# A change to a kernel

A Trainium2 kernel in raw Bass. Each change is traced through the code before it is run; then its result is given, and at the end why.

## The inputs

From the reference program:

~~~python
D_MODEL = 1024
BATCH = 1
SEQ = 256
DEPTH = 1
GRID_W = 64
CTX_LEN = 256
MLSTM_HEADS = 4
MLSTM_DH = 128
MLSTM_W = MLSTM_HEADS * MLSTM_DH
MLSTM_CHUNK = 64
QK_CONV = 3
N_GATES = 4 * MLSTM_HEADS
ATTN_HEADS = 8
KV_HEADS = 2
ATTN_DH = 64
ATTN_W = ATTN_HEADS * ATTN_DH
KV_W = KV_HEADS * ATTN_DH
GQA_GROUP = ATTN_HEADS // KV_HEADS
WINDOW = 128
ATTN_BLOCK = 128
ROPE_BASE = 10000.0
ROPE_AXIS_PAIRS = ATTN_DH // 4
MIX_W = MLSTM_W + ATTN_W
IN_SPLITS = (2 * MLSTM_W, 3 * MLSTM_W, 4 * MLSTM_W, 4 * MLSTM_W + N_GATES,
             4 * MLSTM_W + N_GATES + ATTN_W, 4 * MLSTM_W + N_GATES + ATTN_W + KV_W)
IN_COLS = 4 * MLSTM_W + N_GATES + ATTN_W + 2 * KV_W
D_FF = 2816
FFN_CONV = 3
EPS = 1e-6
DEPTH_2 = 2
N_EVEN = (DEPTH_2 + 1) // 2
N_ODD = DEPTH_2 // 2
CHUNK = 128
Q_BLOCK = 128
RET_HEADS = 8
RET_DK = 64
RET_DV = 64
RET_WIDTH = RET_HEADS * RET_DV
SSD_HEADS = 8
SSD_HEADDIM = 64
SSD_INNER = SSD_HEADS * SSD_HEADDIM
SSD_GROUPS = 2
SSD_STATE = 128
SSD_CONV = 5
def setup_inputs(seed=0):
    out = dict(first_inputs(seed))
    for name, value in second_inputs(seed + 1).items():
        if name != "x":
            out[name + "_2"] = value
    return out
def setup_inputs(seed=0):
    import zlib
    import numpy as np
    out = dict(_drawn_inputs(seed))
    spreads = {}
    factors = {'norm_mix': 8.0,
     'norm_ffn': 6.684,
     'qk_conv_b': 43.503,
     'mlstm_norm': 8.0,
     'attn_sink': 8.0,
     'ffn_conv_b': 8.0,
     'ssd_conv_b_2': 6.353,
     'ssd_d_2': 8.0,
     'ssd_norm_w_2': 7.917,
     'ret_gn_w_2': 8.0,
     'mla_q_norm_w_2': 8.0,
     'mla_kv_norm_w_2': 8.0,
     'final_norm_w_2': 7.741}
    for name, (base, spread) in spreads.items():
        noise = np.random.default_rng([zlib.crc32(name.encode()), seed]).standard_normal(out[name].shape)
        drawn = base * np.exp(spread * noise) if base else spread * noise
        out[name] = jnp.asarray(drawn.astype(out[name].dtype))
    for name, factor in factors.items():
        out[name] = (out[name] * factor).astype(out[name].dtype)
    return out
~~~

## The kernel

This version passes the check below. Parts that the changes do not touch are left out, as marked.

~~~python
from contextlib import ExitStack
import numpy as np
import concourse.bass as bass
from concourse import mybir
from concourse.alu_op_type import AluOpType as ALU
ACT = mybir.ActivationFunctionType
F32 = mybir.dt.float32
F32R = mybir.dt.float32r
AX_X = mybir.AxisListType.X
P = 128
D = 1024
KD = D // P
CTX = LAT = 256
TOK = CTX + LAT
TT = TOK // P
L0, L1 = CTX, TOK
# ... lines 17 to 24 left out
ROUND = 6
ARENA = KF * 2 * TOK
AHEAD = 2
# ... lines 28 to 30 left out
LH, LN, LR, LV = 16, 64, 32, 64
LQ = LN + LR
# ... lines 33 to 37 left out
    after = np.where(s <= t, 0.0, NEG)
# ... lines 39 to 59 left out
def packed(parts):
    at, n = {}, 0
    for name, a in parts.items():
        at[name] = (n, n + a.shape[1])
# ... lines 64 to 68 left out
    def __init__(self, name, units, width, steps=1, takes=1, parts=1):
        self.name, self.units, self.width = name, units, width
        self.steps, self.takes, self.parts = steps, takes, parts
# ... lines 72 to 82 left out
def weight_phases():
# ... lines 84 to 109 left out
    unit = step = taken = 0
    ada = 16
    for f in out:
# ... lines 113 to 115 left out
        f.first_unit, f.first_step, f.first_taken = unit, step, taken
        unit += f.units
        step += f.units * f.steps
        taken += f.products
# ... lines 120 to 123 left out
        self.engine, self.sem, self.n, self.moving = engine, sem, 0, 0
    def then(self, instruction):
        self.n += 1
        instruction.then_inc(self.sem, 1)
        self.engine.wait_ge(self.sem, self.moving + self.n)
def unit_rounds(engine, start, stop, body, chain=None, links=0, size=ROUND):
    rounds, left = divmod(stop - start, size)
    if rounds > 1:
        n0 = chain.n if chain else 0
        with engine.Fori(0, rounds) as r:
            if chain:
                chain.moving = r * links
            for j in range(start, start + size):
                body(r * size + j, j, r)
        if chain:
            assert chain.n == n0 + links, chain.n - n0
            chain.moving, chain.n = 0, n0 + rounds * links
    else:
        for u in range(start, start + rounds * size):
            body(u, u, 0)
    for u in range(start + rounds * size, stop):
        body(u, u, 0)
def build(nc, dram, small_at, tables_at, layers=3):
    ph = weight_phases()
    run = [n for n in ph]
    if layers < 3:
        run = run[:run.index("in1" if layers == 1 else "cq")]
    with ExitStack() as stack:
# ... lines 152 to 170 left out
        with nc.sbuf_tensor("arena", [P, ARENA], F32) as arena:
            pass
        with (nc.sbuf_tensor("hidden_hi", [P, KF, TOK], F32R) as hidden_hi,
              nc.sbuf_tensor("hidden_lo", [P, KF, TOK], F32R) as hidden_lo):
            pass
        stack.enter_context(nc.sbuf_tensor("arena_end", [P, ARENA], F32))
        with nc.sbuf_tensor("scratch", [P, 2 * KD * TOK], F32) as scratch:
            pass
        with (nc.sbuf_tensor("cq_hi", [P, 6, LAT], F32R) as cq_hi,
              nc.sbuf_tensor("cq_lo", [P, 6, LAT], F32R) as cq_lo,
              nc.sbuf_tensor("ckv_hi", [P, 2, TOK], F32R) as ckv_hi,
              nc.sbuf_tensor("ckv_lo", [P, 2, TOK], F32R) as ckv_lo):
# ... lines 183 to 185 left out
        bank = [stack.enter_context(nc.psum_tensor(f"bank{i}", [P, 512], F32)) for i in range(6)]
        products = stack.enter_context(nc.psum_tensor("products", [P, 1024], F32))
        bank += [products[:, 0:512], products[:, 512:1024]]
        def S(name, *dims):
            a, b = small_at[name]
            v = small[:, a:b]
            if dims:
                return v.rearrange("p (a b) -> p a b", a=dims[0])
            return v
        def tables(layer):
            at = tables_at[layer]
            start = ARENA - max(b for _, b in at.values())
            def C(name, a=None):
                v = arena[:, start + at[name][0]:start + at[name][1]]
                return v.rearrange("p (a b) -> p a b", a=a) if a else v
            return C, arena[:, start:]
        (C0, room0), (C1, room1), (C2, room2) = (tables(i) for i in range(3))
        ident, ones = fixed[:, 0:P], fixed[:, P:2 * P]
        class Carve:
            def __init__(self, tensor, at=0, limit=ARENA):
                self.tensor, self.at, self.limit = tensor, at, limit
            def __call__(self, *dims):
                n = int(np.prod(dims))
                v = self.tensor[:, self.at:self.at + n]
                self.at += n
                assert self.at <= self.limit, self.at
                if len(dims) == 2:
                    return v.rearrange("p (a b) -> p a b", a=dims[0])
                if len(dims) == 3:
                    return v.rearrange("p (a b c) -> p a b c", a=dims[0], b=dims[1])
                return v
# ... lines 217 to 222 left out
        c = Carve(arena, 0, limit(0))
# ... lines 224 to 226 left out
        att0 = attention_memory(Carve(arena, c.at, limit(0)))
# ... lines 228 to 232 left out
        den_a, den_e, hid = c(512), c(512), c(512)
        hm, sq_m, sig = c(MH, LAT), c(MH, LAT), c(MH, LAT)
        c = Carve(scratch)
        ex, prob_m = c(2, TT, LAT), [c(2 * TT, LAT), c(2 * TT, LAT)]
        c = Carve(arena, 0, limit(1))
        t1 = c(24, TOK)
        vr, y1 = c(TT, 512), c(8, TOK)
# ... lines 240 to 249 stand in the diff
        log_r, nega = c(16), c(16)
        c = Carve(arena, 0, limit(2))
        qh, kh, vl = c(LH, LAT), c(LH, TOK), c(TT, 1024)
        att2 = attention_memory(Carve(arena, c.at, limit(2)))
        cq, ckv, kpe = c(6, LAT), c(2, TOK), c(TOK)
        kswap = c(2, 2 * LAT)
        sq_l = c(2, TOK)
        def cq_sq(i):
            return scratch[:, 5632 + i * LAT:5632 + (i + 1) * LAT]
        names = [
            "small_in", "fixed_in", "x_in", "ctx2_in", "tables_in", "out_done",
            "rounded", "split", "steps", "taken",
            "cond_in", "cond_ready", "ada_sum", "ada_used",
            "squared", "added", "sums_in", "sum_ready", "std_ready", "h_work", "h_round", "h_split",
            "x_ready", "y_ready",
            "vector_order", "scalar_order",
            "conv_act", "lf_in", "lf_exp", "lf_ready", "cum_ready", "cum_taken", "rows_ready",
            "rows_taken", "ml_bcast", "ml_s", "ml_arg", "ml_e", "ml_p", "ml_num", "ml_h", "ml_sq",
# ... lines 268 to 274 stand in the diff
        s = {n: sem(n) for n in names}
        full = [sem(f"slot_full{i}") for i in range(SLOTS)]
        ada_full = [sem(f"ada_full{i}") for i in range(SLOTS)]
        all_units = [(ph[n], u) for n in run for u in range(ph[n].units)]
        def loaded(engine, f, j, r):
            g = f.first_unit + j
            engine.wait_ge(full[g % SLOTS], r * (16 * ROUND // SLOTS) + 16 * (g // SLOTS + 1))
        def raw_slot(f, j):
# ... lines 283 to 286 left out
        def source(f, j, r):
            if f.parts == 1:
# ... lines 289 to 297 left out
        def _(sp):
            sp.dma_start(small[:, :], dram["small"]).then_inc(s["small_in"], 16)
            def load(g):
                f, u = all_units[g]
                if g >= SLOTS:
                    f0, u0 = all_units[g - SLOTS]
                    sp.wait_ge(s["split"], f0.first_unit + u0 + 1)
# ... lines 305 to 307 left out
            def load_ada(k, more=0):
                if k >= SLOTS:
                    sp.wait_ge(s["ada_used"], more + (k - SLOTS + 1))
                sp.dma_start(ada_w[:, k % SLOTS, :], dram[f"ada{k // 48}"][more + k % 48])\
                  .then_inc(ada_full[k % SLOTS], 16)
            def load_carried(f, j, r):
                if j % f.every == 0:
                    for q in range(f.number):
                        load_ada(f.first_ada + j // f.every * f.number + q, r * (ROUND // f.every * f.number))
            def load_in_phase(f):
                def body(u, j, r):
                    sp.wait_ge(s["split"], r * f.round + (f.first_unit + j - SLOTS + 1))
                    sp.dma_start(raw_slot(f, j), source(f, j, r)).then_inc(full[(f.first_unit + j) % SLOTS], 16)
                    load_carried(f, j - SLOTS, r)
                return body
# ... lines 323 to 331 left out
            for name in run:
                f = ph[name]
# ... lines 334 to 336 left out
                for u in range(min(f.units, SLOTS)):
                    load(g + u)
                    if g + u == 2:
                        sp.dma_start(room0, dram["table0"]).then_inc(s["tables_in"], 16)
                if f.units > SLOTS:
                    unit_rounds(sp, SLOTS, f.units, load_in_phase(f), size=f.round)
                g += f.units
            sp.wait_ge(s["x_ready"], 2 if layers == 3 else 1)
            if layers == 2:
                sp.wait_ge(s["taken"], ph["cq"].first_taken)
# ... lines 347 to 349 left out
        def _(pe):
            norms = [0]
            h_ready = [0]
            def room(t, r=0, per_round=0):
                if t >= BANKS:
                    pe.wait_ge(s["taken"], r * per_round + (t - BANKS + 1))
# ... lines 356 to 370 left out
            def linear(name, t0, t1, K=KD, hi=None, lo=None, M=P, gate=None):
                f = ph[name]
                hi, lo = (h_hi, h_lo) if hi is None else (hi, lo)
                n, parts = t1 - t0, f.parts
                def body(u, j, r):
                    pe.wait_ge(s["split"], r * f.round + (f.first_unit + j + 1))
                    k0, k1 = f.tiles(j) if parts > 1 else (0, K)
                    w_h, w_l = (part_slot(x, f, j, k1 - k0) for x in (w_hi, w_lo))
                    t = f.first_taken + j // parts
                    if j % parts == 0:
                        room(t, r, f.round // parts)
                    for k in range(k0, k1):
                        if gate and u is j and j < parts:
# ... lines 384 to 386 left out
                    last.then_inc(s["steps"], 1)
                if gate:
                    for u in range(parts):
                        body(u, u, 0)
                    unit_rounds(pe, parts, f.units, body, size=f.round)
                else:
                    unit_rounds(pe, 0, f.units, body, size=f.round)
            def token_linear(name, K=KD, hi=None, lo=None, gate=None):
# ... lines 395 to 398 left out
                for u in range(0, f.units, pair):
                    pe.wait_ge(s["split"], f.first_unit + u + pair)
# ... lines 401 to 411 left out
                    for i in range(TT):
# ... lines 413 to 422 left out
                        last.then_inc(s["steps"], 1)
            def cumulate(src, off, heads, b, C):
                for d in range(2):
                    order = (0, 1, 2, 3) if d == 0 else (1, 0, 3, 2)
                    for n, i in enumerate(order):
                        col = (d * TT + i) * heads
                        out = b[:, col:col + heads]
                        for e in range(n):
                            pe.matmul(out, ones, src[:, order[e], off[d]:off[d] + heads],
                                      start=(e == 0), stop=False)
                        last = pe.matmul(out, C("upto" if d == 0 else "since"),
                                         src[:, i, off[d]:off[d] + heads], start=(n == 0), stop=True)
                return last
            def mlstm():
# ... lines 437 to 449 left out
                def before(h):
                    pick = ident[0:MH, h:h + 1].to_broadcast([MH, P])
# ... lines 452 to 520 left out
            def mixer1():
                def ret_scores(h):
                    t, p0, b = h // 2, 64 * (h % 2), 3 * (h % 2)
                    if h >= 2:
                        pe.wait_ge(s["rt_p"], h - 1)
# ... lines 526 to 532 left out
                    last.then_inc(s["rt_s"], 1)
                def weighted(h, v, ready, taken, out, done):
                    t, p0 = h // 2, 64 * (h % 2)
                    pe.wait_ge(ready, h + 1)
                    if t >= 2 and h % 2 == 0:
                        pe.wait_ge(taken, t - 1)
                    b = bank[out + t % 2]
                    for i in range(TT):
                        lat = i >= 2
                        last = pe.matmul(b[p0:p0 + 64, L0 if lat else 0:L1], v[:, i, h * 64:(h + 1) * 64],
                                         pr[:, 2, (i - 2) * LAT:(i - 1) * LAT] if lat else pr[:, i, :],
                                         start=(i == 0), stop=(i == TT - 1))
                    last.then_inc(done, 1)
                pe.wait_ge(s["rope_ready"], 2)
                ret_scores(0)
                for h in range(RH):
                    if h + 1 < RH:
                        ret_scores(h + 1)
                    weighted(h, vr, s["rt_p"], s["rt_y"], 6, s["rt_o"])
                for r in range(2):
                    for i in range(4):
                        if r == 0:
                            pe.wait_ge(s["rt_y"], 4)
                        else:
                            pe.wait_ge(s["gn_in"], i + 1)
                        src = y1[:, i, :] if r == 0 else y_sq[:, i, :]
                        pe.matmul(bank[i][:, :], C1("half_mean"), src, start=True, stop=True)\
                          .then_inc(s["gn_sum"], 1)
                for i in range(TT):
                    pe.wait_ge(s["conv_act"], 8 + 8)
# ... lines 563 to 568 left out
                cumulate(la, (0, 8), RH, bank[7], C1).then_inc(s["cum_ready"], 1)
# ... lines 570 to 588 left out
                def spread(h):
                    pick = ident[0:RH, h:h + 1].to_broadcast([RH, P])
# ... lines 591 to 630 left out
            pe.wait_ge(s["rope_ready"], 1)
# ... lines 632 to 648 left out
            linear("out1", 0, TOK, gate=next_h())
# ... lines 650 to 660 left out
            f = ph["uk"]
            for u in range(f.units):
                pe.wait_ge(s["split"], f.first_unit + u + 1)
                w_h, w_l = (part_slot(x, f, u, 2) for x in (w_hi, w_lo))
                for i in range(4):
                    t = f.first_taken + 4 * u + i
# ... lines 667 to 670 left out
                    last.then_inc(s["steps"], 1)
            token_linear("uv", K=2, hi=ckv_hi, lo=ckv_lo)
            pe.wait_ge(s["taken"], ph["out2"].first_taken)
# ... lines 674 to 681 left out
        def _(act):
            chain = Chain(act, s["scalar_order"])
            norms = [0]
            h_count = [0]
            rounded = [0]
            def round_next():
                q = rounded[0]
                rounded[0] += 1
                f, u = all_units[q]
                loaded(act, f, u, 0)
                if q >= SLOTS:
# ... lines 693 to 699 stand in the diff
                    q = f.first_unit + u + AHEAD
                    if q < len(all_units) and (more or u + AHEAD < f.units) and rounded[0] <= q:
                        round_next()
                    if job:
                        job(u, u, 0)
                def body(u, j, r):
                    w = j + AHEAD
                    loaded(act, f, w, r)
                    act.wait_ge(s["steps"], r * ROUND + (f.first_step + w - SLOTS + 1))
# ... lines 709 to 719 stand in the diff
                        alone(u)
            def square(k, t0, t1):
                if k > SLOTS:
                    act.wait_ge(s["added"], norms[0] * (KD - 1) + k - 3)
                dst = work[:, k % 3, t0:t1] if k else sq_sum[:, t0:t1]
                act.activation(dst, X[:, k, t0:t1], ACT.Square).then_inc(s["squared"], 1)
            def squares(t0, t1):
# ... lines 727 to 733 left out
            def round_h(src, t0, t1):
                for k in range(KD):
                    act.wait_ge(s["h_work"], h_count[0] + k + 1)
                    act.activation(h_hi[:, k, t0:t1], src(k)[:, t0:t1], ACT.Copy).then_inc(s["h_round"], 1)
# ... lines 738 to 740 left out
            def softplus_part(ready, x):
                act.wait_ge(s["lf_in"], ready)
                chain.then(act.activation(x, x, ACT.Exp))
                act.activation(x, x, ACT.Ln, bias=1.0).then_inc(s["lf_exp"], 1)
            def attention(m, a0, heads, scale, sinks):
                def exps(a):
# ... lines 747 to 749 left out
                    src = m["masked"][a % 3] if sinks else score_bank(a)[:, :]
                    e = act.activation(m["prob"][a % 3], src, ACT.Exp, bias=m["nmax"][:, a:a + 1],
                                       scale=scale, accum_out=m["total"][:, a:a + 1])
                    if sinks:
                        e = act.activation(m["esink"][:, a:a + 1], S("sink")[:, a // 2:a // 2 + 1],
                                           ACT.Exp, bias=m["nmax"][:, a:a + 1])
                    e.then_inc(s["att_e"], 1)
                def keep(a):
# ... lines 758 to 766 left out
                for a in range(2 * heads):
                    keep(a)
                    if a + 2 < 2 * heads:
                        exps(a + 2)
            def out_and_squares(name, t0, t1):
                f = ph[name]
                def job(u, j, r):
                    act.wait_ge(s["taken"], f.first_taken + u + 1)
                    square(u, t0, t1)
                phase(name, job)
            def down_and_squares(name, t0, t1, more):
                f = ph[name]
                def job(u, j, r):
                    if u % 3 == 2:
                        act.wait_ge(s["taken"], f.first_taken + u // 3 + 1)
                        square(u // 3, t0, t1)
                phase(name, job, more)
            def silu_gates(n, t0, t1):
                f = ph[f"up{n}"]
                def job(u, j, r):
                    if j % 2 == 0:
                        act.wait_ge(s["steps"], r * ROUND + (f.first_step + j + 1))
                        act.wait_ge(s["hid_done"], r * (ROUND // 2) + (KF * n + j // 2 + 1))
                        act.activation(work[:, (j // 2) % 3, t0:t1], bank_of(f.first_taken + j)[:, 0:t1 - t0],
                                       ACT.Silu).then_inc(s["up_act"], 1)
                phase(f"up{n}", job)
            def silu_cond(n):
                act.wait_ge(s["cond_in"], 16 * (n + 1))
                act.activation(cond[:, :, :], cond[:, :, :], ACT.Silu).then_inc(s["cond_ready"], 1)
# ... lines 796 to 803 left out
            phase("va_gates")
            phase("vm")
            def conv_silu(name, dst, first, n):
                f = ph[name]
                def job(u, j, r):
                    act.wait_ge(s["taken"], f.first_taken + u + 1)
                    act.activation(dst[:, u, :], conv[:, (first + u) % 2, 0:n], ACT.Silu)\
                       .then_inc(s["conv_act"], 1)
                phase(name, job)
            conv_silu("km", km, 0, TOK)
            conv_silu("qm", qm, 4, LAT)
            phase("ka")
            phase("qa")
            phase("om")
            softplus_part(1, gtmp)
            for h in range(MH):
# ... lines 820 to 822 left out
                for d in range(2):
                    for i in range(TT):
                        src = narg[:, d, 0, :] if i < 2 else narg[:, d, i - 1, :]
                        last = act.activation(ex[:, d, i, :], src, ACT.Exp, bias=g_bias[:, d, i, h:h + 1])
# ... lines 827 to 840 left out
            def gelu(u, j, r):
                if j % 2 == 0:
                    act.wait_ge(s["up_conv"], r * (ROUND // 2) + (j // 2 + 1))
# ... lines 844 to 846 left out
            phase("up0", gelu)
            down_and_squares("down0", L0, L1, False)
            rms_std(L0, L1)
            if layers == 1:
                return
            act.wait_ge(s["x_ready"], 1)
            act.dma_start(room1, dram["table1"]).then_inc(s["tables_in"], 16)
            act.wait_ge(s["ctx2_in"], 16)
            squares(0, TOK)
            rms_std(0, TOK)
# ... lines 857 to 871 stand in the diff
                    act.wait_ge(s["rt_p"], h)
                act.activation(ea[:, 0:2, 0:LAT], ea[:, 2, :].rearrange("p (a b) -> p a b", a=2), ACT.Exp)
                for d, dst in ((0, ea), (1, eb)):
                    last = act.activation(dst[:, 0:2, L0:L1], C1("far_f" if d == 0 else "far_b", 2), ACT.Exp,
                                          scale=log_r[:, d * RH + h:d * RH + h + 1])
                last.then_inc(s["rt_e"], 1)
            for i in range(4):
# ... lines 879 to 881 left out
            for i in range(4):
                act.activation(t1[:, 8 + i, :], t1[:, 8 + i, :], ACT.Silu)
                last = act.activation(t1[:, 12 + i, :], t1[:, 12 + i, :], ACT.Silu)
# ... lines 885 to 899 left out
            round_h(lambda k: y1[:, k, :], 0, TOK)
            out_and_squares("out1", 0, TOK)
# ... lines 902 to 907 left out
            act.dma_start(room2, dram["table2"]).then_inc(s["tables_in"], 16)
# ... lines 909 to 912 left out
            phase("cq")
            phase("ckv")
            phase("kpe")
# ... lines 916 to 923 left out
            act.activation(kh[LN:LQ, :, :], kpe[LN:LQ, :].unsqueeze(1).to_broadcast([LR, LH, TOK]),
                           ACT.Copy).then_inc(s["kpe_done"], 1)
            phase("uq")
            phase("uk")
            phase("uv")
# ... lines 929 to 936 left out
        def _(pool):
            done = [0]
            h_count = [0]
            def low_next():
                q = done[0]
                done[0] += 1
                f, u = all_units[q]
                pool.wait_ge(s["rounded"], q + 1)
                pool.tensor_tensor(part_slot(w_lo, f, u), raw_slot(f, u), part_slot(w_hi, f, u).bitcast(F32),
                                   ALU.subtract).then_inc(s["split"], 1)
            def lows(*names):
                for name in names:
                    f = ph[name]
                    start = AHEAD if name == names[0] else 0
                    if f.units - start >= 2 * f.round:
                        def body(u, j, r, f=f):
                            pool.wait_ge(s["rounded"], r * f.round + (f.first_unit + j + 1))
                            pool.tensor_tensor(part_slot(w_lo, f, j), raw_slot(f, j),
                                               part_slot(w_hi, f, j).bitcast(F32),
                                               ALU.subtract).then_inc(s["split"], 1)
                        unit_rounds(pool, start, f.units, body, size=f.round)
                        done[0] += f.units - start
                    else:
                        while done[0] < f.first_unit + f.units:
                            low_next()
            def low_h(src, t0, t1):
                for k in range(KD):
                    pool.wait_ge(s["h_round"], h_count[0] + k + 1)
                    pool.tensor_tensor(h_lo[:, k, t0:t1], src(k)[:, t0:t1], h_hi[:, k, t0:t1].bitcast(F32),
# ... lines 966 to 976 left out
            lows("va_gates", "vm", "km", "qm", "ka", "qa", "om", "out0")
            two()
            low_h(work_tile, L0, L1)
            lows("up0", "down0")
            if layers == 1:
                return
            two()
# ... lines 984 to 997 stand in the diff
            low_h(work_tile, 0, TOK)
            lows("up1", "down1")
            if layers == 2:
                return
            two()
            low_h(work_tile, 0, TOK)
            lows("cq", "ckv", "kpe", "uq", "uk", "uv", "out2")
# ... lines 1005 to 1008 left out
        def _(dve):
            chain = Chain(dve, s["vector_order"])
            then = chain.then
# ... lines 1012 to 1017 left out
            def product_in(f, j, r=0):
                dve.wait_ge(s["steps"], r * (ROUND * f.steps) + (f.first_step + j + 1))
            layer = [0]
            def ada_unit(k, r=0, each=0):
                dve.wait_ge(ada_full[k % SLOTS], r * (16 * each // SLOTS) + 16 * (k // SLOTS + 1))
                for m in range(2):
                    if k or m:
                        dve.wait_ge(s["ada_sum"], r * (2 * each) + (2 * k + m))
                    dve.tensor_tensor_reduce(products[:, :], ada_w[:, k % SLOTS, :], cond[:, m, :], 1.0, 0.0,
                                             ALU.mult, ALU.add, ada_sums[:, k % SLOTS, m:m + 1]).then_inc(s["ada_sum"], 1)
# ... lines 1028 to 1030 left out
            def carried(f, j, r=0):
                if f.name == "up0" and j == 0:
                    dve.wait_ge(s["cond_ready"], 2)
                if j % f.every == 0:
                    for q in range(f.number):
                        ada_unit(f.first_ada + j // f.every * f.number + q, r, ROUND // f.every * f.number)
            def add_bias(a, b):
# ... lines 1038 to 1040 left out
                then(dve.tensor_tensor(m, m, S(f"b_ada{n}")[:, a:b].unsqueeze(2).to_broadcast([P, b - a, 2]),
                                       ALU.add))
            def norm_gain(which):
                n = layer[0]
                sc = mod[:, n % 2, 24 * which + 8:24 * which + 16, :]
                if n == 0:
                    g = S("norm_mix" if which == 0 else "norm_ffn").unsqueeze(2).to_broadcast([P, KD, 2])
                    then(dve.scalar_tensor_tensor(out=gain[:, which, :, :], in0=sc, scalar=1.0, in1=g,
                                                  op0=ALU.add, op1=ALU.mult))
                else:
                    then(dve.tensor_scalar(gain[:, which, :, :], sc, 1.0, None, ALU.add))
            def add_square(k, t0, t1):
# ... lines 1053 to 1056 left out
                dve.tensor_tensor(sq_sum[:, t0:t1], sq_sum[:, t0:t1], work[:, k % 3, t0:t1], ALU.add)\
# ... lines 1058 to 1068 left out
            def norm(which, both):
# ... lines 1070 to 1072 left out
                for k in range(KD):
# ... lines 1074 to 1077 left out
                    for a, b, m in ([(0, L0, 1)] if both else []) + [(L0, L1, 0)]:
                        last = dve.tensor_scalar(w[:, a:b], w[:, a:b], gain[:, which, k, m:m + 1],
                                                 mod[:, layer[0] % 2, 24 * which + k, m:m + 1], ALU.mult, ALU.add)
                    last.then_inc(s["h_work"], 1)
                h_count[0] += KD
            def final_norm(name):
                inverse_rms(L0, L1)
                for k in range(KD):
                    x = X[:, k, L0:L1]
# ... lines 1087 to 1093 stand in the diff
                    for i in range(takes):
# ... lines 1095 to 1101 stand in the diff
                half = len(taps) // 2
                d, x = (v.rearrange("p (a b) -> p a b", a=segs) for v in (dst, src))
                w = d.shape[2]
                then(dve.tensor_scalar(dst, src, taps[half], bias, ALU.mult, ALU.add))
                last = None
                for n, tap in enumerate(taps):
                    o = n - half
                    if o == 0:
                        continue
                    if last is not None:
                        then(last)
                    lo, hi = max(0, -o), w - max(0, o)
                    last = dve.scalar_tensor_tensor(out=d[:, :, lo:hi], in0=x[:, :, lo + o:hi + o],
                                                    scalar=tap, in1=d[:, :, lo:hi], op0=ALU.mult, op1=ALU.add)
                return last
# ... lines 1117 to 1124 left out
            def mlstm():
# ... lines 1126 to 1142 left out
                dve.tensor_tensor(rows[0:MH, 2:4, :], rows[0:MH, 0:2, :],
                                  bank[2][0:MH, :].rearrange("p (a b) -> p a b", a=2), ALU.add)\
                   .then_inc(s["rows_taken"], 1)
                def arguments(h):
# ... lines 1147 to 1149 left out
                    for d in range(2):
                        m = bank[0][:, d * LAT:(d + 1) * LAT]
                        dve.tensor_scalar(narg[:, d, 0, :], m, -1.0, None, ALU.mult)
                        last = dve.scalar_tensor_tensor(
                            out=narg[:, d, 1:3, :], in0=m.unsqueeze(1).to_broadcast([P, 2, LAT]), scalar=-1.0,
                            in1=C0("after" if d == 0 else "before", 2), op0=ALU.mult, op1=ALU.add)
# ... lines 1156 to 1168 left out
                def ratio(h):
# ... lines 1170 to 1176 left out
                    dve.tensor_tensor(hm[:, h, :], hid[:, 0:LAT], hid[:, LAT:2 * LAT], ALU.add)\
# ... lines 1178 to 1190 left out
                for h in range(MH):
                    last = dve.scalar_tensor_tensor(out=hm[:, h, :], in0=hm[:, h, :],
                                                    scalar=S("mlstm_norm")[:, h:h + 1], in1=sig[:, h, :],
# ... lines 1194 to 1199 left out
            def attention(m, a0, heads, scale, sinks, tile0):
                if sinks:
                    then(dve.tensor_scalar(m["nsink"], S("sink"), -1.0, None, ALU.mult))
                def peaks(a):
                    h, t = divmod(a, 2)
                    dve.wait_ge(s["att_s"], a0 + a + 1)
                    if sinks:
                        if a >= 3:
                            dve.wait_ge(s["att_e"], a0 + a - 2)
                        then(dve.tensor_tensor_reduce(m["masked"][a % 3], score_bank(a)[:, :],
                                                      C0("window", 2)[:, t, :], 1.0, -3e38, ALU.add, ALU.max,
# ... lines 1211 to 1217 left out
                def divide(a):
                    dve.wait_ge(s["att_e"], a0 + a + 1)
                    one = m["total"][:, a:a + 1]
                    if sinks:
                        then(dve.tensor_tensor(one, one, m["esink"][:, a:a + 1], ALU.add))
# ... lines 1223 to 1241 left out
            def residual(name, chunk, both):
                f = ph[name]
                units = f.parts
                t0 = 0 if both else L0
                for k in range(KD):
                    product_in(f, units * (k + 1) - 1)
                    b = bank_of(f.first_taken + k)
                    for a, e, m in ([(0, L0, 1)] if both else []) + [(L0, L1, 0)]:
                        last = dve.scalar_tensor_tensor(out=X[:, k, a:e], in0=b[:, a - t0:e - t0],
                                                        scalar=mod[:, layer[0] % 2, 8 * chunk + k, m:m + 1],
                                                        in1=X[:, k, a:e], op0=ALU.mult, op1=ALU.add)
                    last.then_inc(s["taken"], 1)
# ... lines 1254 to 1261 left out
            def gated(f, j, r, t0, t1):
                i = r * (ROUND // 2) + j // 2
                product_in(f, j, r)
                w = work[:, (j // 2) % 3, t0:t1]
                dve.tensor_tensor(w, w, bank_of(f.first_taken + j)[:, 0:t1 - t0], ALU.mult).then_inc(s["taken"], 2)
                dve.wait_ge(s["taken"], r * ROUND + (f.first_taken + j + 1))
                hidden(i, w, t0, t1)
            def ffn0():
                norm(1, False)
                dve.nop().then_inc(s["hid_done"], 3)
                w, b = S("ffn_conv_w", 3), S("ffn_conv_b")
                f = ph["up0"]
                def unit(u, j, r):
                    i = r * (ROUND // 2) + j // 2
                    if j % 2 == 0:
                        product_in(f, j, r)
                        dve.wait_ge(s["hid_done"], r * (ROUND // 2) + (j // 2 + 1))
                        conv_taps(work[:, (j // 2) % 3, L0:L1], bank_of(f.first_taken + j)[:, 0:LAT],
                                  [w[:, q, bass.ds(i, 1)] for q in range(3)], b[:, bass.ds(i, 1)], 1)\
                            .then_inc(s["up_conv"], 1)
                    else:
                        dve.wait_ge(s["up_act"], r * (ROUND // 2) + (j // 2 + 1))
                        gated(f, j, r, L0, L1)
                    carried(f, j, r)
                unit_rounds(dve, 0, f.units, unit, chain, 9)
                residual("down0", 5, False)
            def swiglu(n, both):
                t0 = 0 if both else L0
                norm(1, both)
                f = ph[f"up{n}"]
                def unit(u, j, r):
                    if j % 2:
                        dve.wait_ge(s["up_act"], r * (ROUND // 2) + (KF * n + j // 2 + 1))
                        gated(f, j, r, t0, L1)
                    carried(f, j, r)
                unit_rounds(dve, 0, f.units, unit, chain, 3)
                residual(f"down{n}", 5, both)
# ... lines 1299 to 1306 stand in the diff
                minus_abs(dtmp[:, 0, :], lg)
                dve.wait_ge(s["lf_exp"], 2)
                then(dve.scalar_tensor_tensor(out=log_r, in0=lg, scalar=0.0, in1=dtmp[:, 0, :], op0=ALU.min,
                                              op1=ALU.subtract))
                minus_abs(dtmp, dt)
                dve.wait_ge(s["lf_exp"], 4)
                then(dve.scalar_tensor_tensor(out=dt, in0=dt, scalar=0.0, in1=dtmp, op0=ALU.max, op1=ALU.add))
# ... lines 1314 to 1332 stand in the diff
                        dve.wait_ge(s["rt_e"], h)
                    rf, rb = log_r[:, h:h + 1], log_r[:, RH + h:RH + h + 1]
                    arg = ea[:, 2, :]
                    then(dve.tensor_scalar(arg, C1("dist_b"), rb, None, ALU.mult))
                    dve.scalar_tensor_tensor(out=arg, in0=C1("dist_f"), scalar=rf, in1=arg, op0=ALU.mult,
                                             op1=ALU.add).then_inc(s["rt_arg"], 1)
                    dve.wait_ge(s["rt_e"], h + 1)
                    then(dve.tensor_tensor(ea[:, 0:2, L0:L1], ea[:, 0:2, L0:L1], eb[:, 0:2, L0:L1], ALU.add))
                    dve.wait_ge(s["rt_s"], h + 1)
                    if h:
                        dve.wait_ge(s["rt_o"], h)
                    sb0 = 3 * (h % 2)
                    for i in range(2):
                        dve.scalar_tensor_tensor(out=pr[:, i, :], in0=bank[sb0 + i][:, :], scalar=0.125,
                                                 in1=ea[:, i, :], op0=ALU.mult, op1=ALU.mult)
                    dve.scalar_tensor_tensor(
                        out=pr[:, 2, :].rearrange("p (a b) -> p a b", a=2),
                        in0=bank[sb0 + 2][:, :].rearrange("p (a b) -> p a b", a=2), scalar=0.125,
                        in1=ea[:, 0:2, 0:LAT], op0=ALU.mult, op1=ALU.mult).then_inc(s["rt_p"], 1)
                    if h % 2 and h > 1:
                        dve.wait_ge(s["rt_o"], h - 1)
                        copy(y1[:, h // 2 - 1, :], bank[6 + (h // 2 - 1) % 2][:, :]).then_inc(s["rt_y"], 1)
                dve.wait_ge(s["rt_o"], RH)
                copy(y1[:, 3, :], bank[7][:, :]).then_inc(s["rt_y"], 1)
                dve.wait_ge(s["rt_y"], 4)
                for i in range(4):
                    dve.wait_ge(s["gn_sum"], i + 1)
                    then(dve.tensor_tensor(y1[:, i, :], y1[:, i, :], bank[i][:, :], ALU.subtract))
                    dve.tensor_tensor(y_sq[:, i, :], y1[:, i, :], y1[:, i, :], ALU.mult).then_inc(s["gn_in"], 1)
                dve.wait_ge(s["gn_std"], 1)
                then(dve.reciprocal(y_sq, y_sq))
                for i in range(4):
                    last = dve.scalar_tensor_tensor(out=y_sq[:, i, :], in0=y_sq[:, i, :],
                                                    scalar=S("gn_w")[:, i:i + 1], in1=y1[:, i, :],
# ... lines 1367 to 1369 left out
                dve.tensor_tensor(y1[:, 0:4, :], y_sq, t1[:, 8:12, :], ALU.mult).then_inc(s["gn_done"], 1)
# ... lines 1371 to 1378 left out
                def parts(v, i):
                    return v[:, i, :] if i < 2 else v[:, 2, (i - 2) * LAT:(i - 1) * LAT]
                for h in range(RH):
                    for d, e in ((0, ea), (1, eb)):
                        dve.wait_ge(s["sd_b"], 2 * h + d + 1)
                        g = bank[3 + d][:, :]
                        mask = C1("after" if d == 0 else "before", 2)
                        gl = g[:, L0:L1].unsqueeze(1).to_broadcast([P, 2, LAT])
                        gc = g[:, 0:L0].unsqueeze(1).to_broadcast([P, 2, LAT])
                        dve.tensor_tensor(e[:, 0:2, 0:L0], gc, mask, ALU.add)
                        copy(e[:, 0:2, L0:L1], gl)
                        dve.tensor_tensor(e[:, 2, :].rearrange("p (a b) -> p a b", a=2), gl, mask, ALU.add)\
                           .then_inc(s["sd_arg"], 1)
                    dve.wait_ge(s["sd_e"], 2 * h + 1)
                    for i in range(TT):
                        last = dve.tensor_scalar(parts(ea, i), parts(ea, i), dt[:, i, h:h + 1], None, ALU.mult)
                    then(last)
                    dve.wait_ge(s["sd_e"], 2 * h + 2)
                    for i in range(TT):
                        last = dve.scalar_tensor_tensor(out=parts(eb, i), in0=parts(eb, i),
                                                        scalar=dt[:, i, RH + h:RH + h + 1], in1=parts(ea, i),
                                                        op0=ALU.mult, op1=ALU.add)
# ... lines 1401 to 1404 left out
                    for i in range(3):
                        last = dve.tensor_tensor(pr[:, i, :], eb[:, i, :], bank[i][:, :], ALU.mult)
                    last.then_inc(s["sd_p"], 1)
                    dve.wait_ge(s["sd_p"], h + 1)
                    if h % 2 and h > 1:
                        dve.wait_ge(s["sd_o"], h - 1)
                        copy(y1[:, 4 + h // 2 - 1, :], bank[5 + (h // 2 - 1) % 2][:, :]).then_inc(s["sd_y"], 1)
                dve.wait_ge(s["sd_o"], RH)
                copy(y1[:, 7, :], bank[6][:, :]).then_inc(s["sd_y"], 1)
                dve.wait_ge(s["sd_y"], 4)
                for i in range(4):
                    y = y1[:, 4 + i, :]
                    then(dve.scalar_tensor_tensor(out=y, in0=t1[:, 16 + i, :], scalar=S("ssd_d")[:, i:i + 1],
                                                  in1=y, op0=ALU.mult, op1=ALU.add))
# ... lines 1419 to 1424 left out
                for i in range(4):
                    y = y1[:, 4 + i, :]
                    dve.scalar_tensor_tensor(out=y, in0=y, scalar=S("ssd_norm")[:, i:i + 1],
                                             in1=std[:, :], op0=ALU.mult, op1=ALU.mult).then_inc(s["h_work"], 1)
                h_count[0] += KD
            def mixer2():
                each_product("cq", lambda p, b: copy(cq[:, p, :], b[:, 0:LAT]))
                each_product("ckv", lambda p, b: copy(ckv[:, p, :], b[:, :]))
                each_product("kpe", lambda p, b: copy(kpe[LN:LQ, :], b[LN:LQ, :]))
                taken("uq")
# ... lines 1435 to 1440 left out
                for i in range(6):
                    last = dve.scalar_tensor_tensor(out=cq[:, i, :], in0=cq[:, i, :], scalar=S("q_norm")[:, i:i + 1],
# ... lines 1443 to 1449 left out
                for i in range(2):
                    last = dve.scalar_tensor_tensor(out=ckv[:, i, :], in0=ckv[:, i, :],
                                                    scalar=S("kv_norm")[:, i:i + 1], in1=std[:, :],
# ... lines 1453 to 1456 left out
                dve.wait_ge(s["tables_in"], 48)
                cs, sn = (C2(x)[LN:LQ, :] for x in ("cos", "sin"))
# ... lines 1459 to 1495 left out
            w, cb = S("qk_conv_w", 3), S("qk_conv_b")
            for name, before, first, n in (("km", 0, MH, TOK), ("qm", MH, 0, LAT)):
                def convolve(p, b, before=before, first=first, n=n):
                    if before + p >= 2:
                        dve.wait_ge(s["conv_act"], before + p - 1)
                    c = first + p
                    return conv_taps(conv[:, (before + p) % 2, 0:n], b[:, 0:n],
                                     [w[:, q, c:c + 1] for q in range(3)], cb[:, c:c + 1], n // 256)
# ... lines 1504 to 1508 left out
            dve.wait_ge(s["tables_in"], 16)
            cs, sn = (C0(x).unsqueeze(1) for x in ("cos", "sin"))
# ... lines 1511 to 1516 left out
            last.then_inc(s["rope_ready"], 1)
            dve.wait_ge(s["rope_ready"], 1)
# ... lines 1519 to 1629 left out
~~~

## The check

Each version is built for the chip and then run in the instruction-level simulator with its race detector on. The run must end, and the outputs must be finite and agree with the reference within bounds. A version can fail by a data race, a semaphore race, a deadlock, NaN or inf, wrong values, a read of memory that it has not written, or a refusal by the build. The simulator fills memory that was never written with NaN and refuses most reads of bytes that still belong to an earlier tile. The race detector takes semaphore waits and drains, with what follows from them, as order. Queue order serves between TensorE's matmuls and transposes, except in the row-tile case below; on another engine it does not order a compute instruction's write after an earlier compute instruction's read, whatever the distance. It also counts as data races, when nothing orders them, two engines on one PSUM bank and 32-partition quadrant, reads included; two matmuls from different row tiles of one tiling mode into one bank and quadrant; and two Pool instructions in which different Q7 cores both read or both write the same 16 partitions, the cores being counted from each operand's start partition. A wait on an engine's compute instruction covers its earlier compute instructions. Most reads of SBUF or PSUM bytes last written under another tensor's name are refused, padding included.

## Change 1, to the kernel above

~~~diff
--- before.py
+++ after.py
@@ -240,10 +240,10 @@
         dt = c(TT, 16)
         c = Carve(scratch, 0, 8192)
         xt, grow = c(TT, 512), c(2, TOK)
-        swap_r = Carve(scratch, c.at)(KD, LAT)
         y_sq = Carve(scratch, c.at)(4, 512)
         ea, eb, pr = c(3, 512), c(3, 512), c(3, 512)
-        conv1 = pr[:, 0:2, :]
+        swap_r = y1[:, 0:4, :].rearrange("p a (b t) -> p (a b) t", b=2)
+        conv1 = y1[:, 4:6, :]
         c = Carve(scratch, 3072 + 3 * 3 * 512, 8192)
         dtmp, la = c(TT, 16), c(TT, 16)
         gs, ngs = c(2, TT, RH), c(2, TT, RH)
@@ -268,7 +268,7 @@
             "ml_sum", "ml_std", "ml_y", "rope_ready",
             "att_s", "att_m", "att_e", "att_p", "att_t", "att_pt", "att_o", "att_y",
             "up_conv", "up_act", "hid_done",
-            "swap_done", "conv_ready", "rt_s", "rt_arg", "rt_e", "rt_p", "rt_o", "rt_y",
+            "swap_done", "rt_s", "rt_arg", "rt_e", "rt_p", "rt_o", "rt_y",
             "gn_in", "gn_sum", "gn_std", "gn_act", "gn_done", "sd_t", "sd_tt", "sd_b", "sd_s",
             "sd_arg", "sd_e", "sd_p", "sd_o", "sd_y", "sn_in", "sn_sum", "sn_std",
             "lq_in", "lq_sum", "lq_std", "lq_done", "kpe_in", "kpe_done"]
@@ -693,7 +693,7 @@
                     f0, u0 = all_units[q - SLOTS]
                     act.wait_ge(s["steps"], f0.steps_after(u0))
                 act.activation(part_slot(w_hi, f, u), raw_slot(f, u), ACT.Copy).then_inc(s["rounded"], 1)
-            def phase(name, job=None, more=True):
+            def phase(name, job=None, more=True, looped=None):
                 f = ph[name]
                 assert rounded[0] == f.first_unit + min(AHEAD, f.units) or f.units < AHEAD, name
                 def alone(u):
@@ -709,11 +709,12 @@
                     act.activation(part_slot(w_hi, f, w), raw_slot(f, w), ACT.Copy).then_inc(s["rounded"], 1)
                     if job:
                         job(u, j, r)
-                if f.units - AHEAD - 1 >= 2 * ROUND and f.parts == 1:
+                stop = looped or f.units - AHEAD
+                if stop - 1 >= 2 * ROUND and f.parts == 1:
                     alone(0)
-                    unit_rounds(act, 1, f.units - AHEAD, body)
-                    rounded[0] += f.units - AHEAD - 1
-                    for u in range(f.units - AHEAD, f.units):
+                    unit_rounds(act, 1, stop, body)
+                    rounded[0] += stop - 1
+                    for u in range(stop, f.units):
                         alone(u)
                 else:
                     for u in range(f.units):
@@ -857,15 +858,22 @@
             round_next()
             round_next()
             round_h(work_tile, 0, TOK)
-            phase("in1")
+            def silu_xbc(u, j, r):
+                if u == 13:
+                    act.wait_ge(s["taken"], ph["in1"].first_taken + 8)
+                    act.wait_ge(s["steps"], ph["in1"].first_step + 12)
+                    for q in range(4):
+                        act.dma_start(swap_r[32 * q:32 * q + 32, :, :],
+                                      t1[32 * (q ^ 1):32 * (q ^ 1) + 32, 0:8, L0:L1]).then_inc(s["swap_done"], 16)
+                if u >= 16:
+                    act.wait_ge(s["taken"], ph["in1"].first_taken + u + 1)
+                    act.activation(t1[:, u, :], conv1[:, u % 2, :], ACT.Silu).then_inc(s["conv_act"], 1)
+            phase("in1", lambda u, j, r: silu_xbc(u, j, r) if j > 12 else None, looped=13)
             phase("vr")
             phase("dt")
             softplus_part(2, dtmp[:, 0, :])
             softplus_part(3, dtmp)
             act.activation(nega, S("a_log"), ACT.Exp).then_inc(s["lf_exp"], 1)
-            for i in range(8):
-                act.wait_ge(s["conv_ready"], i + 1)
-                act.activation(t1[:, 16 + i, :], conv1[:, i % 2, :], ACT.Silu).then_inc(s["conv_act"], 1)
             for h in range(RH):
                 act.wait_ge(s["rt_arg"], h + 1)
                 if h:
@@ -984,14 +992,6 @@
             low_h(work_tile, 0, TOK)
             lows("in1", "vr", "dt")
             two()
-            pool.wait_ge(s["taken"], ph["out1"].first_taken)
-            pool.wait_ge(s["split"], done[0])
-            for q in range(4):
-                if q:
-                    pool.wait_ge(s["swap_done"], q)
-                src = t1[32 * (q ^ 1):32 * (q ^ 1) + 32, 0:8, L0:L1]
-                pool.tensor_copy(swap_r[32 * q:32 * q + 32, :, :], src).then_inc(s["swap_done"], 1)
-            pool.wait_ge(s["swap_done"], 4)
             low_h(lambda k: y1[:, k, :], 0, TOK)
             lows("out1")
             two()
@@ -1087,7 +1087,7 @@
                     last = dve.scalar_tensor_tensor(out=x, in0=x, scalar=S(name)[:, k:k + 1],
                                                     in1=std[:, L0:L1], op0=ALU.mult, op1=ALU.mult)
                 last.then_inc(s["x_ready"], 1)
-            def each_product(name, body, chain_links=0):
+            def each_product(name, body, start=0, stop=None):
                 f = ph[name]
                 takes = int(f.takes)
                 def unit(u, j, r):
@@ -1095,7 +1095,7 @@
                         dve.wait_ge(s["steps"], r * (ROUND * f.steps) + (f.first_step + j * takes + i + 1))
                         body(u * takes + i, bank_of(f.first_taken + j * takes + i)).then_inc(s["taken"], 1)
                     carried(f, j, r)
-                unit_rounds(dve, 0, f.units, unit, chain, chain_links)
+                unit_rounds(dve, start, stop or f.units, unit)
             def taken(name):
                 dve.wait_ge(s["taken"], ph[name].first_taken)
             def conv_taps(dst, src, taps, bias, segs):
@@ -1299,8 +1299,24 @@
             def mixer1():
                 def keep(p, b):
                     return copy(t1[:, bass.ds(p, 1), :].rearrange("p a b -> p (a b)"), b[:, :])
-                each_product("in1", keep)
+                w, cb = S("ssd_conv_w", 5), S("ssd_conv_b")
+                def convolve(p, b):
+                    i = p - 16
+                    if i >= 2:
+                        dve.wait_ge(s["conv_act"], 8 + i - 1)
+                    return conv_taps(conv1[:, i % 2, :], b[:, :], [w[:, q, i:i + 1] for q in range(5)],
+                                     cb[:, i:i + 1], 2)
+                each_product("in1", keep, 0, 12)
+                each_product("in1", keep, 12, 16)
+                each_product("in1", convolve, 16)
                 each_product("vr", lambda p, b: copy(vr[:, p % TT, p // TT * 256:(p // TT + 1) * 256], b[:, 0:256]))
+                dve.wait_ge(s["swap_done"], 64)
+                dve.wait_ge(s["tables_in"], 32)
+                lat = t1[:, 0:8, L0:L1]
+                cs, sn = (C1(x).unsqueeze(1).to_broadcast([P, KD, LAT]) for x in ("cos", "sin"))
+                dve.tensor_tensor(swap_r, swap_r, sn, ALU.mult)
+                then(dve.tensor_tensor(lat, lat, cs, ALU.mult))
+                dve.tensor_tensor(lat, lat, swap_r, ALU.add).then_inc(s["rope_ready"], 1)
                 each_product("dt", lambda p, b: dve.tensor_tensor(dt[:, p, :], b[:, 0:16], S("dt_bias"), ALU.add))
                 taken("out1")
                 lg = S("decay_logit")
@@ -1314,19 +1330,6 @@
                 dve.scalar_tensor_tensor(out=la, in0=dt, scalar=-1.0,
                                          in1=nega.unsqueeze(1).to_broadcast([P, TT, 16]),
                                          op0=ALU.mult, op1=ALU.mult).then_inc(s["lf_ready"], 1)
-                w, b = S("ssd_conv_w", 5), S("ssd_conv_b")
-                for i in range(8):
-                    if i >= 2:
-                        dve.wait_ge(s["conv_act"], 8 + i - 1)
-                    conv_taps(conv1[:, i % 2, :], t1[:, 16 + i, :], [w[:, q, i:i + 1] for q in range(5)],
-                              b[:, i:i + 1], 2).then_inc(s["conv_ready"], 1)
-                dve.wait_ge(s["swap_done"], 4)
-                dve.wait_ge(s["tables_in"], 32)
-                lat = t1[:, 0:8, L0:L1]
-                cs, sn = (C1(x).unsqueeze(1).to_broadcast([P, KD, LAT]) for x in ("cos", "sin"))
-                dve.tensor_tensor(swap_r, swap_r, sn, ALU.mult)
-                then(dve.tensor_tensor(lat, lat, cs, ALU.mult))
-                dve.tensor_tensor(lat, lat, swap_r, ALU.add).then_inc(s["rope_ready"], 1)
                 dve.wait_ge(s["rope_ready"], 2)
                 for h in range(RH):
                     if h:
~~~

### Trace

1. Hunks in order.
 - Memory: `swap_r` moves from scratch to `y1[:, 0:4, :]` viewed as [P, 8, 256]; `conv1` moves from `pr[:, 0:2]` to `y1[:, 4:6, :]`.
 - Names: `conv_ready` is dropped.
 - ACT `phase`: new `looped` sets `stop`, where the rounds end.
 - ACT "in1": a job `silu_xbc` issues four DMAs into `swap_r` at u = 13 and SiLUs at u = 16..23; the later SiLU loop goes.
 - Pool: the swap copies and their waits go.
 - DVE `each_product`: `start`/`stop` replace the chain links.
 - DVE `mixer1`: "in1" is split 0..12, 12..16, 16..24; the last part convolves straight from PSUM; the rotation moves between "vr" and "dt".

2. Placement. In layer 1's arena carve `t1` takes floats 0..12288, `vr` 12288..14336, `y1` 14336..18432. Nothing is enlarged. The `swap_r` view has 4 × 2 blocks of 256, so 8 × 256, as before. In scratch, `c.at` is 2048 + 1024 = 3072 for `y_sq` and for `ea`, unchanged. All new writers and readers use the name `arena`: DMA and DVE write the bytes before any read.

3. ACT loop. `t1` holds 24 tiles, one per "in1" unit. `looped=13` gives `stop - 1 = 12 >= 12`, so `alone(0)`, then `unit_rounds(act, 1, 13, body)` with 2 rounds, j = 1..6, then `alone(13)`..`alone(23)`. Rounding: entry has units 0 and 1 rounded; `alone(0)` rounds 2; the loop rounds 3..14; `rounded[0]` becomes first + 15. `alone(13)` asks q = first + 15 and `rounded[0] <= q` holds, so unit 15 is next. No unit is skipped or doubled. The job filter `j > 12` is false for j = 0..6, so the register-valued u never reaches `u == 13`.

4. DVE loop. `each_product("in1", keep, 0, 12)`: 2 rounds, j = 0..5, the same step formula `r * (ROUND * f.steps)`. Range 12..16: divmod(4, 6) = (0, 4), so static u = 12..15 with r = 0 and absolute counts. Range 16..24: one round, not more than one, so static 16..21 and then 22, 23. Slices `w[:, q, i:i + 1]` thus have integer i = 0..7. In "in1" the chain in `conv_taps` runs only outside `Fori`, so its missing `moving` update does not matter there. `carried` also gets absolute j with r = 0, so its k and waits agree with those of a loop tail. Would an unseen caller pass `chain_links`? The calls printed do not; the qk-convolution call is left out.

5. Convolution from PSUM. `tensor_scalar(dst, src, ...)` has one PSUM input; each `scalar_tensor_tensor` has in0 in PSUM and in1 in SBUF. The Trainium skill's PSUM page permits VectorE at most one tensor input from PSUM, so these are legal. The intermediate taps go through `then`; the last one carries `taken`, so PE's `room` wait opens the bank only when all five reads are over. No TensorE write meets these reads.

6. `conv1` slots. DVE waits `conv_act` for `8 + i - 1` when i >= 2: i = 2 waits 9, the SiLU of u = 16; i = 7 waits 14, the SiLU of i = 5, which had the same slot 1. Eight earlier increments come from km and qm (4 + 4). ACT waits `taken` for first + u + 1, then reads `conv1[:, u % 2, :]`; u = 16 gives slot 0, matching i = 0. Both directions are ordered.

7. Does that form a cycle? `alone(16)` rounds unit 18 before waiting for `taken` 17. PE needs unit 16's split, from unit 16's rounding, already done at `alone(14)`. DVE's unit 16 needs no `conv_act`; unit 18 needs the SiLU of 16, which follows unit 16's `taken`. At u = 23: the SiLU needs `taken` 24, and DVE's i = 7 needs only the SiLU of u = 21. There is progress on every trip.

8. The swap DMAs. At u = 13 ACT waits `taken` first + 8, so DVE's copies of tiles 0..7 have completed, and `steps` first_step + 12. Unit 11's step needs roundings that ACT has already issued. Each DMA moves 32 partitions, source group q ^ 1, dims 8 × 256; the four destinations fill all 128 partitions. Four increments of 16 share `swap_done`; the only printed consumer is DVE's `wait_ge(s["swap_done"], 64)`, the full total, so partial completions cannot satisfy it. The old waits began from 0, so layer 0 leaves no count there.

9. What occupied `y1` before? `hidden_lo` in "down0", read by PE. `steps` in "in1" follow "down0" on PE, so the DMA writes and the DVE convolution writes come after those reads. DVE's hidden writes precede PE's reads. Layer 0's own arena accesses on ACT precede DVE's `up_act` waits and hence `taken`; the DMA, though issued from ACT's queue, is ordered by that chain.

10. Rotation. After "vr", DVE waits `swap_done` 64 and `tables_in` 32 (16 from table0, 16 from table1, issued by ACT before "in1"). `lat` was written by DVE's copies: is there a wait covering that same-engine read? The copies increment `taken`, ACT waits it, the DMAs follow, and DVE waits the DMAs, so the order is transitive. The first multiply precedes the `then` multiply, whose wait covers both before the final add. `rope_ready` becomes 2, which PE and DVE both await; the first copy into `y1[:, 0]` therefore follows the last read of `swap_r`.

11. Later users of `conv1` bytes. DVE's copies into `y1[:, 4]` and `y1[:, 5]` wait `sd_o`; PE gets there after `conv_act` 16, so all eight SiLUs have read. `t1[:, 16:24]` is now written only by ACT. PE waits `conv_act` 16 before its SSD work, and DVE reads `t1[:, 16 + i, :]` after `sd_y`, downstream of PE. Before, raw copies sat in those tiles; no printed reader wants the raw values.

12. Removed Pool waits. `taken` out1 and `split` served the copies. The remaining `two()` body is unseen, but `low_next` waits `rounded`, and ACT waits `steps` before rounding over a slot. `low_h` waits `h_round`, produced after `h_work`, far downstream of PE's "in1", "vr" and "dt". Thus `h_lo` is not overwritten early.

13. Values. The bank tile equals the previous copied tile; taps, bias and segments (2 × 256) are unchanged, as are the rotation's operands. The riskiest new access is the DMA into `y1` over the former hidden bytes while "in1" still runs; `act.wait_ge(s["steps"], ph["in1"].first_step + 12)` with the `taken` wait closes it, and `swap_done` 64 closes its reader. No fault was found, so a pass is expected; the residual doubt is the unprinted `each_product` callers.

Verdict before the run: it passes the check (chance of passing: 88 in 100).

### Result

The version failed with a data race.

~~~text
PsumBankConflict: PSUM bank conflict (core 0): PE WRITE(bank0) and the earlier DVE READ(bank0) both use PSUM bank 0, partitions 0-31, and nothing orders them: the earlier instruction is DVE instruction #1048 and engine PE is only synchronized with DVE instructions through #1047.
Prior Instruction I-10764 : DVE TensorTensor wait:S[steps]>=140 out=[dt.float32@arena_set+18448:[[22528, 128], [1, 16]]] in=[dt.float32@bank0_set:[[512, 128], [1, 16]], dt.float32@small_set+364:[[440, 128], [1, 16]]] op=AluOpType.add  update:S[taken]++1
Current Instruction I-3782 :  PE Matmult wait:S[rope_ready]>=2 out=[dt.float32@bank0_set:[[512, 128], [1, 512]]] in=[dt.float32@arena_set:[[22528, 64], [1, 512]], dt.float32@arena_set+2048:[[22528, 64], [1, 128]]] start_tensor_calc=True stop_tensor_calc=True tile_size=(64, 128) tile_position=(0, 0) 
~~~

## Trying a fix

PE's current matmul, after `rope_ready` 2, starts `ret_scores(0)` in bank 0. The earlier read is DVE's "dt" add #1048: `dt` starts at arena float 18432, so output 18448 is `dt[:, 1, :]`. PE is ordered only through DVE #1047. The change put the rotation before `each_product("dt", ...)`, so its `rope_ready` increment no longer covers the four bank reads; in the old order they preceded it. PE then scores heads 0 and 1 in banks 0 to 5 with no other wait on the last three of those reads. PE needs their completion: `taken` at `ph["out1"].first_taken`, the threshold of DVE's own `taken("out1")`. A PE wait before `ret_scores(0)` covers every "dt" bank and keeps the rotation early. Later bank 6 and 7 writes follow it too.

~~~diff
--- before.py
+++ after.py
@@ -545,4 +545,5 @@
                     last.then_inc(done, 1)
                 pe.wait_ge(s["rope_ready"], 2)
+                pe.wait_ge(s["taken"], ph["out1"].first_taken)
                 ret_scores(0)
                 for h in range(RH):
~~~

The last "dt" read raises `taken` to the awaited value, so all four bank reads precede the first score matmul. Those reads need only PE's "dt" steps, likely issued before `mixer1`, and out1's products come later, so no cycle is expected; the old `rope_ready` implied the same wait. No tensor or semaphore is added. The remaining risk is a second fault hidden behind this one, in the moved buffers or in left-out lines. Chance of passing: 88 in 100.

The patched version passed the check.

The run confirms that `pe.wait_ge(s["taken"], ph["out1"].first_taken)` orders the first scores after the "dt" reads, and no second fault showed; the patched version was not run on a chip. The patch cures the fault and keeps the change whole. It gives up any overlap of the scores with those reads. Calling `each_product("dt", ...)` before the rotation would also serve. That the "dt" steps come before `mixer1` rested on left-out lines.

## Why change 1 failed

A wait on an engine's compute instruction covers its earlier compute instructions, and none that come after it; the check's rules say so, and they count a TensorE write and a VectorE read on one bank and quadrant as a race unless they are ordered. Before the change, the late place of the `rope_ready` increment on DVE was what protected these lines.

A chip could be harmed if the two accesses met (not run). The Trainium skill's PSUM page states that such a pair at the same time raises `PSUM_COLLISION`, and the reader mostly gets wrong data; unordered, the matmul could also overwrite the product first.

The trace in hindsight. Step 10 went wrong. It closed with "`rope_ready` becomes 2, which PE and DVE both await" and checked only the SBUF side: `lat`, `swap_r` and `y1`. Step 1 had noted that the rotation moves between "vr" and "dt", but no step asked what the old position had covered.

The printed code showed the missing order; `bank_of` is left out, so that a "dt" product lies in bank 0 comes from the message. `ret_scores(0)` follows `pe.wait_ge(s["rope_ready"], 2)` with `b = 3 * (h % 2)` equal to 0; the "dt" body reads `b[:, 0:16]` from `bank_of(...)`; and `taken("out1")` stands on DVE, where it orders nothing for PE. Step 5 relied on PE's `room` wait, which in the printed code stands before the matmuls of a weight product; the score matmuls use the same banks directly. Step 12 listed the removed Pool waits but not the order that PE lost. Step 13 named the `y1` DMA as the riskiest access, which the message does not concern; the patched version passes with that DMA as it was.

To carry over. When a change moves a semaphore increment earlier on its engine, list the instructions it used to follow and now precedes, and check each waiter for PSUM banks or other memory that it uses on the strength of the old position.
